# A change to a kernel

A Trainium2 kernel in Tile. Each change is traced through the code before it is run; then its result is given, and at the end why.

## The inputs

From the reference program:

~~~python
D_MODEL = 1024
BATCH = 1
SEQ = 256
DEPTH = 2
GRID_W = 64
CTX_LEN = 256
CHUNK = 64
GLA_HEADS = 4
GLA_DK = 64
GLA_DV = 128
GLA_GATE_RANK = 16
GLA_GATE_TAU = 16.0
ATT_Q_HEADS = 8
ATT_KV_HEADS = 2
ATT_HEAD_DIM = 64
ATT_GROUP = ATT_Q_HEADS // ATT_KV_HEADS
ROPE_AXIS_DIM = ATT_HEAD_DIM // 2
ROPE_THETA = 10000.0
Q_BLOCK = 128
HGRN_HEADS = 8
HGRN_DF = 128
HGRN_DV = D_MODEL // HGRN_HEADS
D_FF = ((8 * D_MODEL + 3 * 256 - 1) // (3 * 256)) * 256
EVEN_SIZES = (GLA_HEADS * GLA_DK, GLA_HEADS * GLA_DK, GLA_HEADS * GLA_DV, GLA_HEADS * GLA_DV, 2 * GLA_GATE_RANK,
              ATT_Q_HEADS * ATT_HEAD_DIM, ATT_KV_HEADS * ATT_HEAD_DIM, ATT_KV_HEADS * ATT_HEAD_DIM)
ODD_SIZES = (HGRN_HEADS * HGRN_DF,) * 3 + (HGRN_HEADS * HGRN_DV,) * 2
EVEN_MIX = GLA_HEADS * GLA_DV + ATT_Q_HEADS * ATT_HEAD_DIM
ODD_MIX = HGRN_HEADS * HGRN_DV
N_EVEN = (DEPTH + 1) // 2
N_ODD = DEPTH // 2
EPS = 1e-6
ADA_CHUNKS = 6
H_A = 8
Q_LORA = 256
KV_LORA = 128
NOPE_DIM = 64
def setup_inputs(seed=0):
    out = dict(first_inputs(seed))
    for name, value in second_inputs(seed + 1).items():
        if name != "x":
            out[name + "_2"] = value
    return out
def setup_inputs(seed=0):
    import zlib
    import numpy as np
    out = dict(_drawn_inputs(seed))
    spreads = {}
    factors = {'norm_post_mix': 3.748,
     'norm_pre_ffn': 3.39,
     'norm_post_ffn': 4.23,
     'gla_b_gate': 8.0,
     'gla_out_norm': 5.585,
     'att_q_norm': 8.0,
     'att_k_norm': 8.0,
     'hgrn_lower_bounds': 8.0,
     'hgrn_out_norm': 6.597,
     'norm1_g_2': 8.0,
     'norm2_g_2': 6.705,
     'mla_q_norm_g_2': 8.0,
     'mla_w_uq_2': 4.082,
     'mla_kv_norm_g_2': 8.0,
     'mla_qn_g_2': 8.0,
     'mla_kn_g_2': 8.0,
     's5_a_re_f_2': 64.0,
     's5_a_im_f_2': 59.496,
     's5_b_re_f_2': 64.0,
     's5_b_im_f_2': 64.0,
     's5_c_re_f_2': 64.0,
     's5_c_im_f_2': 64.0,
     's5_log_dt_f_2': 64.0,
     's5_a_re_b_2': 64.0,
     's5_a_im_b_2': 59.832,
     's5_b_re_b_2': 64.0,
     's5_b_im_b_2': 64.0,
     's5_c_re_b_2': 64.0,
     's5_c_im_b_2': 64.0,
     's5_log_dt_b_2': 64.0}
    for name, (base, spread) in spreads.items():
        noise = np.random.default_rng([zlib.crc32(name.encode()), seed]).standard_normal(out[name].shape)
        drawn = base * np.exp(spread * noise) if base else spread * noise
        out[name] = jnp.asarray(drawn.astype(out[name].dtype))
    for name, factor in factors.items():
        out[name] = (out[name] * factor).astype(out[name].dtype)
    return out
~~~

## The kernel

This version passes the check below. Parts that the changes do not touch are left out, as marked.

~~~python
from contextlib import ExitStack
import numpy as np
import concourse.bass as bass
import concourse.tile as tile
from concourse import mybir
F32 = mybir.dt.float32
F32R = mybir.dt.float32r
I32 = mybir.dt.int32
AF = mybir.ActivationFunctionType
ALU = mybir.AluOpType
AX = mybir.AxisListType
PSUM = bass.MemoryType.PSUM
P = 128
# ... lines 14 to 21 left out
PACK = (("cc1", (8, 2)), ("cc2", (8, 2)), ("ident", (128,)), ("selmod", (8,)), ("sel4", (1,)),
        ("hsel", (2,)), ("perm32", (128,)), ("perm16", (32,)), ("blk64", (128,)), ("gains1", (2, 4, 8)),
# ... lines 24 to 29 left out
def in_turn(streams):
    streams = list(streams)
    while streams:
        for g in list(streams):
            if next(g, True) is None:
                yield
            else:
                streams.remove(g)
class Squares:
    def __init__(self, K, N, kt, rows, tag):
        self.K, self.N, self.kt, self.rows, self.tag, self.k, self.ps = K, N, kt, rows, tag, 0, None
    def add(self, src):
# ... lines 42 to 45 left out
        sq = K.sm.tile([P, 512], F32, tag="sq", name=K.n("sq"), bufs=2)
        K.nc.scalar.activation(sq[:rows, :N], src, AF.Square)
        j = k % 4
        K.nc.tensor.matmul(self.ps[32 * j:32 * j + 32, :N], K.ones[:rows, :32], sq[:rows, :N], start=k < 4,
                           stop=k + 4 >= self.kt, skip_group_check=True)
    def rstd(self):
        K, nc, N = self.K, self.K.nc, self.N
        used = 32 * min(self.kt, 4)
        cp = K.sm.tile([P, 512], F32, tag="nt", name=K.n("cp"), bufs=3)
        nc.vector.tensor_copy(cp[:used, :N], self.ps[:used, :N])
        nt = N // P
        p2 = K.psum(self.tag)
        for t in range(nt):
            nc.tensor.matmul(p2[:, t:t + 1], cp[:used, t * P:(t + 1) * P], K.sel4[:used], start=True, stop=True)
        r = K.sm.tile([P, 4], F32, tag="rs", name=K.n("rs"))
        K.rstd_rows(p2[:, :nt], self.kt * self.rows, nt, r[:, :nt])
        bc = K.psum(self.tag)
        for t in range(nt):
            nc.tensor.matmul(bc[:, t * P:(t + 1) * P], r[:, t:t + 1].to_broadcast([P, P]), K.ident,
                             start=True, stop=True)
        return bc
class Kern:
    def __init__(self, tc, A, ctx, dbg=None):
# ... lines 69 to 72 left out
        self.wp = ep(name="wp", bufs=3)
        self.mp = ep(name="mp", bufs=2)
        self.dr = ep(name="dr", bufs=1, space=bass.MemoryType.DRAM)
        self.Xp = ep(name="Xp", bufs=2)
        self.sm = ep(name="sm", bufs=4)
        self.ps = ep(name="ps", bufs=1, space=PSUM)
# ... lines 79 to 89 left out
    def n(self, s):
        self.uid += 1
        return f"{s}_{self.uid}"
    BANKS = {"pm": 1, "pl": 3, "pa": 2, "pb": 2}
    def psum(self, tag):
        return self.ps.tile([P, 512], F32, tag=tag, name=self.n(tag), bufs=self.BANKS[tag])
# ... lines 96 to 112 left out
    def split(self, raw, nk, C, eng=0):
        nc = self.nc
        hi = self.wp.tile([P, nk, C], F32R, tag="hi", name=self.n("hi"), bufs=3)
# ... lines 116 to 120 left out
        mm = self.nc.tensor.matmul
# ... lines 122 to 127 left out
    def linear_fm(self, *a, **k):
        for _ in self.linear_steps(*a, **k):
            pass
    def linear_steps(self, Wd, X, N, consume, xoff=0, kx=0, first=0, tick=False, ends=False):
        nt, _, nk, M = Wd.shape
        ks = [(k, kx + k) for k in range(nk)]
        def weights(c):
            raw = self.wp.tile([P, nk, M], F32, tag="raw", name=self.n("raw"), bufs=4)
# ... lines 136 to 140 left out
        for c in range(tail):
# ... lines 142 to 151 left out
            yield
        if tail < nt:
            ws = [weights(c) for c in range(tail, nt)]
            pss = [self.psum("pl") for _ in ws]
# ... lines 156 to 159 left out
    def linear_tm(self, Wd, X, ntt, consume):
        mm = self.nc.tensor.matmul
        nch, parts, _, nk, C = Wd.shape
        last = parts * nk - 1
        for c in range(nch):
            pss = [self.psum(t) for t in ("pl", "pl", "pl", "pa")[:ntt]]
            for h in range(parts):
                raw = self.wp.tile([P, nk, C], F32, tag="raw", name=self.n("raw"), bufs=4)
# ... lines 168 to 189 left out
    def mods_group(self, s, W, l, g, out, b, pool, bufs):
        nc = self.nc
        ps = self.psum("pm")
        for k in range(KT):
            for h in range(2):
                raw = pool.tile([P, 1024], F32, tag="mraw", name=self.n("mraw"), bufs=bufs)
# ... lines 196 to 200 left out
        cp = self.sm.tile([P, 512], F32, tag="sq", name=self.n("modcp"), bufs=2)
        nc.scalar.copy(cp, ps)
        p2 = self.psum("pm")
        for q in range(4):
            nc.tensor.matmul(p2[:, q * 8:(q + 1) * 8], cp[:, q * P:(q + 1) * P], self.selmod, start=True, stop=True)
        nc.vector.tensor_tensor(
            out[:, :, 2 * g:2 * g + 2, :].rearrange("p v c (jl q) -> p v (c jl) q", q=4),
            p2[:, :32].rearrange("p (q v j) -> p v j q", q=4, v=2),
            b[:, 16 * g:16 * g + 16].rearrange("p (j q) -> p j q", q=4)[:, None, :, :].to_broadcast([P, 2, 4, 4]),
            ALU.add)
    def rstd_rows(self, ss_tok, n, width, out):
        v = self.nc.vector
        ms = self.sm.tile([P, width], F32, tag=f"ms{width}", name=self.n("ms"), bufs=3)
        v.tensor_scalar(ms, ss_tok, 1.0 / n, EPS, ALU.mult, ALU.add)
        y = self.sm.tile([P, width], F32, tag=f"ms{width}", name=self.n("ms"), bufs=3)
        v.tensor_scalar(y.bitcast(I32), ms.bitcast(I32), -0.5, float(0x5F3759DF), ALU.mult, ALU.add)
        t = self.sm.tile([P, width], F32, tag=f"ms{width}", name=self.n("ms"), bufs=3)
        for i in range(3):
            v.tensor_tensor(t, y, y, ALU.mult)
            v.scalar_tensor_tensor(t, t, -0.5, ms, ALU.mult, ALU.mult)
            v.scalar_tensor_tensor(out if i == 2 else y, t, 1.5, y, ALU.add, ALU.mult)
    def rms_bc(self, src, N, kt=KT, rows=P, tag="pa"):
# ... lines 223 to 226 left out
    def squares(self, segs):
        return [Squares(self, b - a, KT, P, tag) for (v, a, b), tag in zip(segs, ("pa", "pb"))]
    def vecA(self, scale, gain, tag):
        t = self.sm.tile([P, 2, KT], F32, tag="vecA", name=self.n("vecA"))
        self.nc.vector.scalar_tensor_tensor(t, scale, 1.0, gain[:, None, :].to_broadcast([P, 2, KT]),
                                            ALU.add, ALU.mult)
        return t
    def vecP(self, m, gain):
        t = self.sm.tile([P, 2, KT], F32, tag="vecA", name=self.n("vecP"))
        self.nc.vector.tensor_tensor(t, m, gain[:, None, :].to_broadcast([P, 2, KT]), ALU.mult)
# ... lines 237 to 241 left out
    def norm_tiles(self, N):
        return [self.Xp.tile([P, KT, N], F32R, tag="X", name=self.n("X")) for _ in range(2)]
# ... lines 244 to 252 left out
    def norm_parts(self, X, x, Av, shift, segs, accs):
        nc = self.nc
        hi, lo = X
        for (v, a, b), bc in zip(segs, [acc.rstd() for acc in accs]):
            n = b - a
            for k in range(KT):
                t = self.sm.tile([P, 512], F32, tag="nt", name=self.n("nt"), bufs=3)[:, :n]
# ... lines 260 to 267 left out
    def residual_rms(self, x, y, Pv, segs, accs):
        nc = self.nc
        new = self.squares(segs)
        for (v, a, b), bc, acc2 in zip(segs, [acc.rstd() for acc in accs], new):
            n = b - a
            for k in range(KT):
                t = self.sm.tile([P, 512], F32, tag="nt", name=self.n("nt"), bufs=3)[:, :n]
# ... lines 275 to 278 left out
    def gated_readout_rows(self, ps_o, h, gain, pool, ss):
        nc = self.nc
        sq = self.sm.tile([P, 512], F32, tag="sq", name=self.n("sq"), bufs=2)
        n = ps_o.shape[1]
        nc.scalar.activation(sq[:, :n], ps_o, AF.Square)
        for tt in range(n // P):
            nc.tensor.matmul(ss[:, 2 * tt + h:2 * tt + h + 1], sq[:, tt * P:(tt + 1) * P], self.ones[:, :1],
# ... lines 286 to 292 left out
    def even_mixer(self, X, mix):
        nc, A = self.nc, self.A
        mm = nc.tensor.matmul
# ... lines 296 to 300 left out
        zp = self.psum("pa")
        for tt in range(4):
            mm(zp[:32, tt * P:(tt + 1) * P], V[:, tt, 640:672], self.ident, start=True, stop=True)
# ... lines 304 to 309 left out
        for t in range(2):
            a = mix.tile([P, 2, 512], F32, tag="g4", name=self.n("gla_a"), bufs=8)
            ab = mix.tile([P, 2, 512], F32, tag="g4", name=self.n("gla_ab"), bufs=8)
            for d in range(2):
                lp = self.psum("pa")
# ... lines 315 to 323 left out
        K2 = [mix.tile([P, 2, 512], F32, tag="g4", name=self.n("K2"), bufs=8) for _ in range(2)]
        Q2 = [mix.tile([P, 2, 512], F32, tag="g4", name=self.n("Q2"), bufs=8) for _ in range(2)]
        qd = [mix.tile([P, 512], F32, tag="qd", name=self.n("qd"), bufs=2) for _ in range(2)]
# ... lines 327 to 329 left out
        ss = self.psum("pb")
        gains = self.even_gains
        def consume(i, ps, *_):
# ... lines 333 to 340 left out
            elif i < 9:
                sq = self.sm.tile([P, 512], F32, tag="sq", name=self.n("sq"), bufs=2)
                nc.scalar.activation(sq, ps, AF.Square)
                j = 8 if i == 4 else 2 * (i - 5)
                for tt in range(4):
                    mm(ss[:, 10 * tt + j:10 * tt + j + 2], sq[:, tt * P:(tt + 1) * P], self.hsel, start=True, stop=True)
# ... lines 347 to 352 left out
        tiles = self.linear_steps(A["ew_fm"], X, 512, consume)
        for _ in range(4):
            next(tiles)
        M = []
        gla = in_turn([self.gla(t, ga[t], K2[t], Q2[t], qd[t], V, sog, gains, M, mix) for t in range(2)])
        for _ in tiles:
            next(gla)
        M += [self.Xp.tile([P, KT, 512], F32R, tag="X", name=self.n("M")) for _ in range(2)]
        for _ in in_turn([gla, self.gqa(qa, kg, ss, V, M, mix)]):
# ... lines 362 to 368 left out
    def gla(self, t, a, K2, Q2, qd, V, sog, gains, M, mix):
        nc = self.nc
        mm = nc.tensor.matmul
# ... lines 372 to 376 left out
        for h in range(2):
            ps = self.psum("pa")
# ... lines 379 to 383 left out
        for lev in range(7):
# ... lines 385 to 392 left out
            for h in range(2):
                ps = self.psum("pa")
# ... lines 395 to 397 left out
                nc.vector.copy_predicated(S[:, h].rearrange("p (t i) -> p t i", t=4),
                                          self.masks[:, lev, None, :].to_broadcast([P, 4, P]),
# ... lines 400 to 402 left out
            t2 = mix.tile([P, 2, nb], F32, tag=f"tot{t}_{lev}", name=self.n("tot"))
# ... lines 404 to 406 left out
            yield
        S128 = g4("S128")
        for h in range(2):
            ps = self.psum("pa")
# ... lines 411 to 420 left out
        for h in range(2):
            ps = self.psum("pa")
# ... lines 423 to 429 left out
        yield
        ss = self.psum("pa")
        oS = []
        for h in range(2):
            po = self.psum("pa")
            vs = slice((2 * t + h) * P, (2 * t + h + 1) * P)
            for j in range(2):
                mm(po[:, 256:512], V[:, j, vs], S256[:, h, j * 256:(j + 1) * 256], start=j == 0, stop=False,
                   skip_group_check=True)
            for tt in (2, 3, 0, 1):
                o = po[:, tt * P:(tt + 1) * P]
# ... lines 441 to 443 left out
            self.dbg(f"gla_o{2 * t + h}", po)
            oS.append(self.gated_readout_rows(po, h, gains[:, 2:3], mix, ss))
        r = self.sm.tile([P, 8], F32, tag="rs16", name=self.n("rs"))
        self.rstd_rows(ss[:, :8], P, 8, r)
        for h in range(2):
            bc = self.psum("pa")
            for tt in range(4):
                mm(bc[:, tt * P:(tt + 1) * P], r[:, tt * 2 + h:tt * 2 + h + 1].to_broadcast([P, P]), self.ident,
# ... lines 452 to 460 left out
    def gqa(self, qa, kg, ss, V, M, mix):
        nc, A = self.nc, self.A
        mm = nc.tensor.matmul
        r = self.sm.tile([P, 4, 10], F32, tag="rs40", name=self.n("rs"), bufs=2)
        self.rstd_rows(ss[:, :40], 64, 40, r.rearrange("p t h -> p (t h)"))
        rq = self.sm.tile([P, 4, 10], F32, tag="rs40", name=self.n("rq"), bufs=2)
        nc.vector.tensor_scalar(rq, r, 0.125, None, ALU.mult)
        bc = self.psum("pb")
        for h in range(2):
            for tt in range(4):
                mm(bc[64 * h:64 * h + 64, tt * P:(tt + 1) * P], r[:, tt, 8 + h:9 + h].to_broadcast([P, 64]),
                   self.ident, start=True, stop=True, skip_group_check=True)
        nc.vector.tensor_tensor(kg, kg, bc, ALU.mult)
        kz = [mix.tile([P, 512], F32, tag=f"kz{h}", name=self.n("kz")) for h in range(2)]
        cs = mix.tile([P, 2, 256], F32, tag="rope", name=self.n("rope"))
        nc.sync.dma_start(cs, A["rope0"])
        def rope(x, outs):
            sw = self.psum("pb")
            mm(sw[:, :256], self.perm32, x, start=True, stop=True)
            t = self.sm.tile([P, 512], F32, tag="nt", name=self.n("nt"), bufs=3)
            nc.vector.tensor_tensor(t[:, :256], sw[:, :256], cs[:, 1], ALU.mult)
            nc.vector.tensor_tensor(x, x, cs[:, 0], ALU.mult)
            for o, rs in outs:
                nc.vector.tensor_tensor(o[rs], x[rs], t[rs, :256], ALU.add)
        for h in range(2):
            rs = slice(64 * h, 64 * h + 64)
            nc.gpsimd.memset(kz[h][64 - 64 * h:128 - 64 * h, :], 0.0)
            nc.gpsimd.tensor_copy(kz[h][rs, :256], kg[rs, :256])
        rope(kg[:, 256:512], [(kz[h][:, 256:512], slice(64 * h, 64 * h + 64)) for h in range(2)])
        for t in range(4):
            rope(qa[:, t, 256:512], [(qa[:, t, 256:512], slice(0, P))])
        yield
        def units():
            for t in range(4):
                yield from self.pair_units(
                    [(qa[:, t], kz[h], V, slice(512 + 64 * h, 576 + 64 * h),
                      lambda tt, t=t, h=h: rq[:, tt, 2 * t + h:2 * t + h + 1]) for h in range(2)],
                    lambda po, t=t: self.put_hl(po, M, 4 + t))
        yield from self.attend(units(), mix)
    def odd_mixer(self, X, mix):
# ... lines 501 to 523 left out
        def proj(p):
            al, ac, Kl, Kc, Q2 = g4("al"), g4("ac"), g4("Kl"), g4("Kc"), g4("Q2")
            q = mix.tile([P, 2, 256], F32, tag="q", name=self.n("q"), bufs=2)
            def consume(i, ps, *_):
                if i < 4:
                    h, d = i // 2, 1 - i % 2
                    hd = 2 * p + h
                    for neg in range(2):
                        s = self.sm.tile([P, 512], F32, tag="nt", name=self.n("sg"), bufs=3)
# ... lines 533 to 550 left out
        for p in range(2):
            for _ in self.hgrn_pair(p, *st.pop(p), V, sog, gain, mix):
                pass
            st[p + 2] = proj(p + 2)
        for _ in in_turn([self.hgrn_pair(p, *st.pop(p), V, sog, gain, mix) for p in (2, 3)]):
            pass
        self.dbg("hgrn_o", sog)
        M = [self.Xp.tile([P, KT, 256], F32R, tag="X", name=self.n("M")) for _ in range(2)]
# ... lines 559 to 562 left out
    def hgrn_pair(self, p, al, ac, Kl, Kc, Q2, q, V, sog, gain, mix):
        nc = self.nc
        mm = nc.tensor.matmul
# ... lines 566 to 571 left out
        ps = self.psum("pa")
# ... lines 573 to 581 left out
        for lev in range(8):
# ... lines 583 to 585 left out
            if lev < 7:
                KC = g2("KC").rearrange("p h n -> p (h n)")
                nc.scalar.copy(vw(KC, 0, [[2 * m, nb], [m, 2], [1, m]]), vw(Kl, 0, pat))
                ps = self.psum("pa")
# ... lines 590 to 592 left out
                nc.vector.copy_predicated(S.rearrange("p h (t i) -> p (h t) i", t=2),
                                          self.masks[:, lev, None, :].to_broadcast([P, 4, P]),
                                          ps.rearrange("p (t i) -> p t i", t=4))
                nc.vector.tensor_tensor(vw(Kl, 0, pat), vw(Kl, 0, pat), self.dyadic(m, DS, nb, tl, "k"), ALU.mult)
            else:
                S128 = g2("S128")
                ps = self.psum("pa")
# ... lines 600 to 616 left out
            yield
        ss = self.psum("pb")
        oS = []
        for h in range(2):
            ps = self.psum("pb")
# ... lines 622 to 628 left out
            po = self.psum("pa")
            vs = slice((2 * p + h) * P, (2 * p + h + 1) * P)
            for j in range(2):
                mm(po[:, :256], V[:, j, vs], S256[:, j * 256:(j + 1) * 256], start=j == 0, stop=False,
                   skip_group_check=True)
            for tt in range(2):
                ts = slice(tt * P, (tt + 1) * P)
                mm(po[:, ts], V[:, 2 + tt, vs], S[:, h, ts], start=False, stop=False, skip_group_check=True)
                mm(po[:, ts], V[:, 3 - tt, vs], S128[:, h, ts], start=False, stop=True, skip_group_check=True)
            oS.append(self.gated_readout_rows(po[:, :256], h, gain, mix, ss))
        r = self.sm.tile([P, 8], F32, tag="rs16", name=self.n("rs"))
        self.rstd_rows(ss[:, :4], P, 4, r[:, :4])
        for h in range(2):
            bc = self.psum("pb")
            for tt in range(2):
                mm(bc[:, tt * P:(tt + 1) * P], r[:, tt * 2 + h:tt * 2 + h + 1].to_broadcast([P, P]), self.ident,
# ... lines 645 to 648 left out
    def attend(self, units, mix):
        last = None
        for u in units:
# ... lines 652 to 655 left out
            yield
        self.attend_v(*last, mix)
    def attend_s(self, u, mix):
# ... lines 659 to 662 left out
        for tt in (2 * seg, 2 * seg + 1):
            ps = self.psum("pl")
            nc.tensor.matmul(ps[:, :nk], q[:, tt * P:(tt + 1) * P], k[:, :nk], start=True, stop=True)
            mx = self.sm.tile([P, 2], F32, tag="mx", name=self.n("mx"))
            nc.vector.tensor_reduce(mx[:, 0:1], ps[:, :nk], AX.X, ALU.max, negate=True)
            nc.vector.tensor_tensor(mx[:, 1:2], mx[:, 0:1], scale(tt), ALU.mult)
            Pm = mix.tile([P, 512], F32, tag="Pm", name=self.n("Pm"), bufs=4)
            sm = self.sm.tile([P, 2], F32, tag="smx", name=self.n("smx"))
            nc.scalar.activation(Pm[:, :nk], ps[:, :nk], AF.Exp, bias=mx[:, 1:2], scale=scale(tt),
                                 accum_out=sm[:, 0:1])
            nc.vector.reciprocal(sm[:, 1:2], sm[:, 0:1])
            nc.vector.tensor_scalar(Pm[:, :nk], Pm[:, :nk], sm[:, 1:2], None, ALU.mult)
            Ps.append(Pm)
        return Ps
    def attend_v(self, u, Ps, mix):
        nc = self.nc
        V, vcols, seg, o, after = u[2], u[3], u[4], u[6](), u[7]
        nk = (seg + 1) * 256
        for i in range(nk // 256):
            pt = self.psum("pl")
            for kk in range(2):
                for qt in range(2):
                    kb = 2 * i + kk
                    nc.tensor.transpose(pt[:, kk * 256 + qt * P:kk * 256 + qt * P + P],
                                        Ps[qt][:, kb * P:(kb + 1) * P], self.ident)
            PT = mix.tile([P, 512], F32, tag="PT", name=self.n("PT"), bufs=2)
            if i == 0:
                nc.scalar.copy(PT, pt)
            else:
                nc.vector.tensor_copy(PT, pt)
            for kk in range(2):
                kb = 2 * i + kk
                nc.tensor.matmul(o, V[:, kb, vcols], PT[:, kk * 256:(kk + 1) * 256], start=kb == 0,
                                 stop=kb == nk // P - 1, skip_group_check=True)
        if after is not None:
            after()
    def pair_units(self, heads, put, tag="pb"):
        hold = []
        def out(h, seg):
            if not hold:
                hold.append(self.psum(tag))
            return hold[0][64 * h:64 * h + 64, 256 * seg:256 * seg + 256]
        for h, (q, k, V, cols, scale) in enumerate(heads):
            for seg in range(2):
                yield (q, k, V, cols, seg, scale, lambda h=h, seg=seg: out(h, seg),
                       (lambda: put(hold[0])) if h == 1 and seg == 1 else None)
    def put_hl(self, src, M, i):
        nc = self.nc
        n = src.shape[1]
        nc.scalar.copy(M[0][:, i, :n], src)
        nc.vector.tensor_tensor(M[1][:, i, :n], src, f32(M[0][:, i, :n]), ALU.subtract)
    def scaled_hl(self, tiles, gain, bc, mix, tag):
        nc = self.nc
        kt = len(tiles)
        hi = mix.tile([P, kt, 512], F32R, tag=tag + "h", name=self.n(tag + "h"))
        lo = mix.tile([P, kt, 512], F32R, tag=tag + "l", name=self.n(tag + "l"))
        for k, t in enumerate(tiles):
            nc.vector.scalar_tensor_tensor(t, t, gain[:, k:k + 1], bc, ALU.mult, ALU.mult)
            nc.scalar.copy(hi[:, k], t)
            nc.vector.tensor_tensor(lo[:, k], t, f32(hi[:, k]), ALU.subtract)
        return hi, lo
    def mla_ret_mixer(self, X, mix):
        nc, A = self.nc, self.A
        mm = nc.tensor.matmul
        V2 = mix.tile([P, 4, 544], F32, tag="V2", name="V2")
        def put(c, tt, ps):
            nc.scalar.copy(V2[:, tt, c * 272:(c + 1) * 272], ps)
        gn = self.mla_gains
        cqs = [mix.tile([P, 512], F32, tag="cq", name=self.n("cq"), bufs=3) for _ in range(3)]
        def g8(name, rows=P):
            return mix.tile([rows, 4, 512], F32, tag="g8", name=self.n(name), bufs=5)
        rq, rk, srg = g8("rq"), g8("rk"), g8("srg")
        def consume(i, ps, *_):
            if i < 3:
                nc.scalar.copy(cqs[i], ps)
            elif i < 7:
                nc.scalar.copy(rq[:, i - 3], ps)
            elif i < 11:
                nc.scalar.mul(rk[:, i - 7], ps, 0.125)
            else:
                nc.scalar.activation(srg[:, i - 11], ps, AF.Silu)
        self.linear_fm(A["bw_fm"][:3], X, 512, consume)
        M = []
        mla = self.mla(cqs, V2, gn, M, mix)
        next(mla)
        self.linear_tm(A["bw_tm"], X, 4, put)
# ... lines 749 to 757 stand in the diff
        mm = nc.tensor.matmul
        bc = self.rms_bc(lambda k: cqs[k], 512, 2)
        cq = self.scaled_hl(cqs[:2], gn[:, 0:2], bc, mix, "cqn")
        bc = self.rms_bc(lambda k: cqs[2], 512, 1)
        ckv = self.scaled_hl(cqs[2:], gn[:, 2:3], bc, mix, "ckvn")
        Vm = mix.tile([P, 4, 512], F32, tag="Vm", name="Vm")
        raw = self.wp.tile([P, 1, 512], F32, tag="raw", name=self.n("raw"), bufs=4)
        nc.sync.dma_start(raw, A["mla_wv"])
        w = self.split(raw, 1, 512)
        for tt in range(4):
            ps = self.psum("pa")
            ts = slice(tt * P, (tt + 1) * P)
            mm(ps, ckv[0][:, 0, ts], w[0][:, 0], start=True, stop=False)
            mm(ps, ckv[0][:, 0, ts], w[1][:, 0], start=False, stop=False)
            mm(ps, ckv[1][:, 0, ts], w[0][:, 0], start=False, stop=True)
            nc.scalar.copy(Vm[:, tt], ps)
        yield
        kp = self.psum("pa")
        for tt in range(4):
            mm(kp[64:96, tt * P:(tt + 1) * P], V2[:, tt, 512:544], self.ident, start=True, stop=True,
               skip_group_check=True)
        sqk = [mix.tile([96, 512], F32, tag=f"sqk{i}", name=f"sqk{i}") for i in range(2)]
        for i in range(2):
            nc.scalar.activation(sqk[i][64:96], kp[64:96, :], AF.Square)
        krr = mix.tile([96, 512], F32, tag="krr", name="krr")
        cs = mix.tile([96, 2, 256], F32, tag="rope", name=self.n("rope"))
        nc.sync.dma_start(cs, A["rope1"])
        nc.scalar.activation(krr[64:96], kp[64:96, :], AF.Identity, scale=gn[64:96, 4:5])
        def rope(x):
            sw = self.psum("pa")
            mm(sw[64:96, :256], self.perm16[64:96, :], x[64:96], start=True, stop=True)
            t = self.sm.tile([P, 512], F32, tag="nt", name=self.n("nt"), bufs=3)
            nc.vector.tensor_tensor(t[64:96, :256], sw[64:96, :256], cs[64:96, 1], ALU.mult)
            nc.vector.tensor_tensor(x[64:96], x[64:96], cs[64:96, 0], ALU.mult)
            nc.vector.tensor_tensor(x[64:96], x[64:96], t[64:96, :256], ALU.add)
        rope(krr[:, 256:512])
# ... lines 794 to 800 stand in the diff
            rk_ = self.wp.tile([P, 1, 4 * 64], F32, tag="raw", name=self.n("raw"), bufs=4)
            nc.sync.dma_start(rk_, A["mla_wk"][g])
            wk = self.split(rk_, 1, 256)
            for j in range(4):
                ps = self.psum("pl")
                self.mm3(ps[:96, :], wq, cq, [(0, 0), (1, 1)], True, True, slice(96 * j, 96 * j + 96), slice(0, 512))
                sq = self.sm.tile([P, 512], F32, tag="sq", name=self.n("sq"), bufs=2)
                nc.scalar.activation(sq[:96], ps[:96, :], AF.Square)
                for tt in range(4):
                    mm(ss[:, 8 * tt + j:8 * tt + j + 1], sq[:96, tt * P:(tt + 1) * P], self.ones[:96, :1],
                       start=True, stop=True)
                nc.scalar.activation(q[:, j], ps[:96, :], AF.Identity, scale=gn[:96, 3:4])
                rope(q[:, j, 256:512])
                ps = self.psum("pl")
                self.mm3(ps[:64, :], wk, ckv, [(0, 0)], True, True, slice(64 * j, 64 * j + 64), slice(0, 512))
                nc.scalar.activation(sqk[j % 2][:64], ps[:64, :], AF.Square)
                for tt in range(4):
                    mm(ss[:, 8 * tt + 4 + j:8 * tt + 5 + j], sqk[j % 2][:, tt * P:(tt + 1) * P], self.ones[:96, :1],
                       start=True, stop=True)
                nc.scalar.activation(K[:64, j], ps[:64, :], AF.Identity, scale=gn[:64, 4:5])
            r = self.sm.tile([P, 4, 8], F32, tag="rs40", name=self.n("rs"), bufs=2)
            self.rstd_rows(ss[:, :32], 96, 32, r.rearrange("p t h -> p (t h)"))
            rs = self.sm.tile([P, 4, 4], F32, tag="rsq", name=self.n("rsq"), bufs=2)
            nc.vector.tensor_scalar(rs, r[:, :, 0:4], float(np.float32(96.0 ** -0.5)), None, ALU.mult)
            for j in range(4):
                bc = self.psum("pa")
                for tt in range(4):
                    mm(bc[:96, tt * P:(tt + 1) * P], r[:, tt, 4 + j:5 + j].to_broadcast([P, 96]), self.ident,
                       start=True, stop=True, skip_group_check=True)
                nc.vector.tensor_tensor(K[:64, j], K[:64, j], bc[:64, :], ALU.mult)
                nc.vector.tensor_tensor(K[64:96, j], krr[64:96], bc[64:96, :], ALU.mult)
            if g == 0:
                yield
            units = []
            for j2 in range(2):
                units += self.pair_units(
                    [(q[:, j], K[:, j], Vm, slice(256 * g + 64 * j, 256 * g + 64 * j + 64),
                      lambda tt, rs=rs, j=j: rs[:, tt, j:j + 1]) for j in (2 * j2, 2 * j2 + 1)],
                    lambda po, i=2 * g + j2: self.put_hl(po, M, i), "pa")
            yield from self.attend(units, mix)
    def retention(self, rq, rk, srg, V2, M, mix):
        nc, A = self.nc, self.A
        mm = nc.tensor.matmul
        raw = self.ret_lg
        x = mix.tile([P, 16], F32, tag="rt1", name="rt_x")
        nc.scalar.activation(x, raw, AF.Exp, scale=float(np.log(2.0)))
        lg = mix.tile([P, 16], F32, tag="rt2", name="rt_lg")
        nc.vector.tensor_scalar(lg, x, 1.0 / 14.0, 1.0 / 13.0, ALU.mult, ALU.add)
        for i in range(12, 0, -1):
            nc.vector.tensor_tensor(lg, lg, x, ALU.mult)
            nc.vector.tensor_scalar(lg, lg, 1.0 / i, None, ALU.add)
        nc.vector.scalar_tensor_tensor(lg, lg, -1.0, x, ALU.mult, ALU.mult)
        big = mix.tile([P, 16], F32, tag="rt3", name="rt_big")
        nc.scalar.activation(big, x, AF.Ln, scale=-1.0, bias=1.0)
        msk = mix.tile([P, 16], I32, tag="rt4", name="rt_msk")
        nc.vector.tensor_scalar(msk, x, 0.25, None, ALU.is_gt)
        nc.vector.copy_predicated(lg, msk, big)
        lgx = mix.tile([P, 2, 16], F32, tag="rt5", name="rt_lgx")
        nc.vector.tensor_scalar(lgx[:, 0], lg, 256.0, None, ALU.mult)
        nc.vector.tensor_scalar(lgx[:, 1], lg, -1.0, None, ALU.mult)
        dl = mix.tile([P, 3, 384], F32, tag="delta", name="delta")
# ... lines 862 to 868 stand in the diff
                xx = w[:, t, 256:512]
                sw = self.psum("pb")
                mm(sw[:, :256], self.perm32, xx, start=True, stop=True)
                tmp = self.sm.tile([P, 512], F32, tag="nt", name=self.n("nt"), bufs=3)
# ... lines 873 to 881 stand in the diff
                W = mix.tile([P, 2, 384], F32, tag="W", name=self.n("W"), bufs=2)
                W2 = mix.tile([P, 2, 384], F32, tag="W", name=self.n("W2"), bufs=2)
                f, b = slice(h, h + 1), slice(8 + h, 9 + h)
                nc.scalar.activation(W[:, 0], dl[:, 1], AF.Exp, scale=lg[:, f])
                nc.scalar.activation(W[:, 1], dl[:, 2], AF.Exp, scale=lg[:, b])
                nc.gpsimd.tensor_tensor(W[:, 0], W[:, 0], W[:, 1], ALU.mult)
                nc.scalar.activation(W2[:, 0], dl[:, 0], AF.Exp, scale=lg[:, f], bias=lgx[:, 0, f])
                nc.scalar.activation(W2[:, 1], dl[:, 0], AF.Exp, scale=lgx[:, 1, b], bias=lgx[:, 0, b])
                nc.gpsimd.tensor_tensor(W2[:, 0], W2[:, 0], W2[:, 1], ALU.add)
                for seg in range(2):
                    isl = slice(seg * 256, seg * 256 + 256)
                    o = po[r, isl]
                    jts = (0, 1) if seg == 0 else (2, 3, 0, 1)
                    for n, jp in enumerate((jts[i], jts[i + 1]) for i in range(0, len(jts), 2)):
                        ps = self.psum("pb")
                        for i, jt in enumerate(jp):
                            mm(ps[:, i * 256:(i + 1) * 256], rk[r, t, jt * P:(jt + 1) * P], rq[r, t, isl],
                               start=True, stop=True)
                        Sd = mix.tile([P, 2, 256], F32, tag="cq", name=self.n("Sd"), bufs=3)
                        w = W2 if seg == 1 and n == 1 else W
                        nc.vector.tensor_tensor(Sd, ps.rearrange("p (t i) -> p t i", t=2),
                                                vw(w, 128, [[-128, 2], [1, 256]]), ALU.mult)
# ... lines 904 to 927 stand in the diff
            self.put_hl(O[:, t], M, 4 + t)
    def s5_poles(self, pool, sc):
        nc, A = self.nc, self.A
        v, act = nc.vector, nc.scalar.activation
        cnt = [0]
        def t(dt=F32):
            cnt[0] += 1
            return pool.tile([P, 128], dt, tag=f"pp{cnt[0]}", name=self.n("pp"))
        def tt(a, b, op, out=None):
            o = t() if out is None else out
            v.tensor_tensor(o, a, b, op)
            return o
        def ts(a, s1, s2, o1, o2=ALU.bypass, out=None):
            o = t() if out is None else out
            v.tensor_scalar(o, a, s1, s2, o1, o2) if s2 is not None else v.tensor_scalar(o, a, s1, None, o1)
            return o
        par = pool.tile([P, 3, 128], F32, tag="par", name="s5par")
        nc.sync.dma_start(par, A["s5_par"])
        are, aim, ldt = par[:, 0], par[:, 1], par[:, 2]
        dt = ldt
        act(dt, ldt, AF.Exp)
        x = tt(dt, are, ALU.mult)
        y = tt(dt, aim, ALU.mult)
        e = t()
        act(e, x, AF.Exp)
        em = ts(x, 1.0 / 10, 1.0, ALU.mult, ALU.add)
        for i in range(9, 1, -1):
            tt(em, x, ALU.mult, em)
            ts(em, 1.0 / i, 1.0, ALU.mult, ALU.add, em)
        tt(em, x, ALU.mult, em)
        em2 = ts(e, -1.0, None, ALU.add)
        x2 = tt(x, x, ALU.mult)
        msk = t(I32)
        v.tensor_scalar(msk, x2, 0.09, None, ALU.is_gt)
        v.copy_predicated(em, msk, em2)
        k = ts(y, float(np.float32(1 / (2 * np.pi))), None, ALU.mult, out=x2)
        ts(k, 12582912.0, None, ALU.add, out=k)
        ts(k, -12582912.0, None, ALU.add, out=k)
        c1 = 6.28125
        c2 = float((np.float32(2 * np.pi - c1).view(np.int32) & np.int32(~0xFFF)).view(np.float32))
        c3 = float(np.float32(2 * np.pi - c1 - c2))
        for c in (c1, c2, c3):
            v.scalar_tensor_tensor(y, k, -c, y, ALU.mult, ALU.add)
        ts(y, 3.1415925, -3.1415925, ALU.min, ALU.max, y)
        sn, s2 = em2, t()
        act(sn, y, AF.Sin)
        act(s2, y, AF.Sin, scale=0.5)
        cm = tt(s2, s2, ALU.mult, s2)
        ts(cm, -2.0, None, ALU.mult, out=cm)
        co = ts(cm, 1.0, None, ALU.add, out=y)
        PG = pool.tile([P, 4, 9, 128], F32, tag="PG", name="PG")
        PW, G = [PG[:, i] for i in range(2)], [PG[:, 2 + i] for i in range(2)]
        tt(e, co, ALU.mult, PW[0][:, 1])
        tt(e, sn, ALU.mult, PW[1][:, 1])
        nr = tt(em, co, ALU.mult, em)
        tt(nr, cm, ALU.add, nr)
        ni = PW[1][:, 1]
        den = tt(are, are, ALU.mult, x)
        d2 = tt(aim, aim, ALU.mult, e)
        tt(den, d2, ALU.add, den)
        v.reciprocal(den, den)
        ph = [t(), t()]
        tt(nr, are, ALU.mult, ph[0])
        tt(ni, aim, ALU.mult, d2)
        tt(ph[0], d2, ALU.add, ph[0])
        tt(ph[0], den, ALU.mult, ph[0])
        tt(ni, are, ALU.mult, ph[1])
        tt(nr, aim, ALU.mult, d2)
        tt(ph[1], d2, ALU.subtract, ph[1])
        tt(ph[1], den, ALU.mult, ph[1])
        for i in range(2):
            v.memset(PW[i][:, 0], 1.0 - i)
        tm = pool.tile([P, 9, 128], F32, tag="tm", name="s5tm")
        def cmul(out, a, b, n):
            bb = [z[:, None, :].to_broadcast([P, n, 128]) for z in b]
            w = tm[:, :n]
            v.tensor_tensor(out[0], a[0], bb[0], ALU.mult)
            v.tensor_tensor(w, a[1], bb[1], ALU.mult)
            v.tensor_tensor(out[0], out[0], w, ALU.subtract)
            v.tensor_tensor(out[1], a[0], bb[1], ALU.mult)
# ... lines 1008 to 1012 left out
        lo, hi = slice(0, 64), slice(64, 128)
# ... lines 1014 to 1029 left out
    def s5_weights(self, pool, sc):
# ... lines 1031 to 1034 left out
        for ch in range(16):
# ... lines 1036 to 1038 left out
            BB, CA, CB = (w[:, o:o + 128].rearrange("p (d g h) -> p d g h", d=2, g=4) for o in (160, 288, 416))
            Dd = w[:, 544:560]
            kp = self.psum("pb")
            for d in range(2):
# ... lines 1043 to 1045 left out
                bs = [x[:, d, :4, None, :].to_broadcast([P, 4, 8, 16]) for x in (BA, BB)]
                Wt = [pool.tile([P, 4, 8, 16], F32, tag="Wt", name=self.n("Wt"), bufs=2) for _ in range(2)]
# ... lines 1048 to 1050 left out
                ps = self.psum("pa")
                for g in range(4):
                    nc.tensor.transpose(ps[:, g * P:(g + 1) * P], Wt[0][:, g].rearrange("p s h -> p (s h)"),
                                        self.ident)
# ... lines 1055 to 1059 left out
                cs = [x[:, d, :, None, :].to_broadcast([P, 4, 9, 16]) for x in (CA, CB)]
                Ec = [pool.tile([P, 4, 9, 16], F32, tag="Ec", name=self.n("Ec"), bufs=3) for _ in range(2)]
                for i in range(2):
                    nc.gpsimd.tensor_tensor(Ec[i], ff[i], cs[i], ALU.mult)
# ... lines 1064 to 1072 left out
                if d == 0:
                    yield
# ... lines 1075 to 1081 left out
            yield
    def s5_u(self, x, Av, shift, segs, sc, accs):
# ... lines 1084 to 1088 left out
        for (v, a, b), bc in zip(segs, bcs):
            for k in range(KT):
                t = self.sm.tile([P, 512], F32, tag="nt", name=self.n("nt"), bufs=3)[:, :b - a]
# ... lines 1092 to 1101 left out
    def s5(self, U, sc, wpool, mix):
        nc = self.nc
        mm = nc.tensor.matmul
# ... lines 1105 to 1113 left out
        py = [self.psum(t) for t in ("pl", "pl", "pl", "pb")]
        lo, hi = slice(0, 64), slice(64, 128)
        for q in range(16):
            w = weights(sc["wv"][q].rearrange("p g d n -> p g (d n)"), "wv")
            ps = self.psum("pa")
# ... lines 1119 to 1122 left out
            VT = self.sm.tile([P, 512], F32, tag="sq", name=self.n("VT"), bufs=2)
            nc.scalar.copy(VT, ps)
            ps = self.psum("pb")
            for i in range(2):
                for d in range(2):
                    nc.tensor.transpose(ps[:, (2 * d + i) * P:(2 * d + i + 1) * P],
                                        VT[:, (2 * i + d) * P:(2 * i + d + 1) * P], self.ident)
# ... lines 1130 to 1132 left out
            w = self.wp.tile([P, 8, 128], F32, tag="raw", name=self.n("wT"), bufs=4)
# ... lines 1134 to 1158 left out
        for i, (tt, (g0, g1)) in enumerate(zip(both, ((0, 18), (18, 64)))):
# ... lines 1160 to 1180 left out
        M = [self.Xp.tile([P, KT, LAT], F32R, tag="X", name=self.n("M")) for _ in range(2)]
        for hf in range(2):
            for b in range(2):
                ps = self.psum("pa")
                for t in range(4):
                    nc.tensor.transpose(ps[:, t * P:(t + 1) * P],
                                        G[:, 4 * b + t, 8 * hf:8 * hf + 8].rearrange("p q h -> p (q h)"), self.ident)
# ... lines 1188 to 1197 left out
    def ffn(self, X, N, Wu, Wd, kind, y, pool, hbufs=12, after=None, between=None):
# ... lines 1199 to 1201 left out
        for b, wd in enumerate(Wd):
# ... lines 1203 to 1205 left out
            def consume(i, ps, *_):
                if kind == "swiglu":
                    if i % 2 == 0:
                        s = self.sm.tile([P, 512], F32, tag="nt", name=self.n("sg"), bufs=3)
# ... lines 1210 to 1214 left out
                else:
                    s = self.sm.tile([P, 512], F32, tag="nt", name=self.n("sg"), bufs=3)
# ... lines 1217 to 1236 left out
def body(tc, A, out, dbg=None):
    with ExitStack() as ctx:
# ... lines 1239 to 1257 left out
        with tc.tile_pool(name="mix0", bufs=1) as mix:
            M = K.even_mixer(X, mix)
# ... lines 1260 to 1284 left out
        with tc.tile_pool(name="mix1", bufs=1) as mix:
# ... lines 1286 to 1288 left out
            M = K.odd_mixer(X, mix)
        with tc.tile_pool(name="in2", bufs=1) as xp:
# ... lines 1291 to 1295 left out
            with tc.tile_pool(name="ffn1", bufs=1) as fp:
# ... lines 1297 to 1306 left out
                accc = Squares(K, CTX, KT, P, "pb")
# ... lines 1308 to 1324 left out
def second(K, tc, xd, s2, sc, m0, X, out):
    nc, A = K.nc, K.A
    g = K.gains2
    with tc.tile_pool(name="mix2", bufs=1) as mix:
        M = K.mla_ret_mixer(X, mix)
        K.dbg("M2", M[0])
    with tc.tile_pool(name="s5w", bufs=1) as wpool:
# ... lines 1332 to 1359 left out
        with tc.tile_pool(name="mix3", bufs=1) as mix:
            M = K.s5(U, sc, wpool, mix)
    with tc.tile_pool(name="ffn3", bufs=1) as fp:
# ... lines 1363 to 1366 left out
        def glu(i, ps, *_):
            if i % 2 == 0:
                sg = K.sm.tile([P, 512], F32, tag="nt", name=K.n("sg"), bufs=3)
# ... lines 1370 to 1382 left out
        def after(k, *_):
# ... lines 1384 to 1390 left out
def _tiles(W, cols=None, rows=None):
    W = np.asarray(W)
    if rows is not None:
        W = W[rows]
    if cols is not None:
        W = W[:, cols]
# ... lines 1397 to 1400 left out
def prep(i):
    f = np.float32
    A = {}
    A["ident"] = np.eye(P, dtype=f)
# ... lines 1405 to 1415 left out
    A["hsel"] = hs
# ... lines 1417 to 1428 left out
    W = np.asarray(i["even_w_in"])[0]
# ... lines 1430 to 1453 left out
    W = np.asarray(i["odd_w_in"])[0]
# ... lines 1455 to 1476 left out
    W = np.asarray(i["w_in_2"])[0]
# ... lines 1478 to 1507 left out
    get = lambda n: np.stack([np.asarray(i[f"s5_{n}_{d}_2"])[0] for d in "fb"])
# ... lines 1509 to 1535 left out
    A["pack"] = np.concatenate([A.pop(n).reshape(P, -1) for n, _ in PACK], 1)
# ... lines 1537 to 1549 left out
~~~

## The check

Each version is built for the chip and then run in the instruction-level simulator with its race detector on. The run must end, and the outputs must be finite and agree with the reference within bounds. A version can fail by a data race, a semaphore race, a deadlock, NaN or inf, wrong values, a read of memory that it has not written, or a refusal by the build. The simulator fills memory that was never written with NaN and refuses most reads of bytes that still belong to an earlier tile. Tile gives a tile its slot at its first write; tiles of one tag take their slots in the order in which the code first writes them, while other ready work may be reordered; a deadlock over slots is found when the kernel is built.

## Change 1, to the kernel above

~~~diff
--- before.py
+++ after.py
@@ -749,9 +749,8 @@
         next(mla)
         self.linear_fm(A["bw_fm"][3:], X, 512, consume, first=3)
         M += [self.Xp.tile([P, KT, 512], F32R, tag="X", name=self.n("M")) for _ in range(2)]
-        for _ in mla:
+        for _ in in_turn([mla, self.retention(rq, rk, srg, V2, M, mix)]):
             pass
-        self.retention(rq, rk, srg, V2, M, mix)
         return M
     def mla(self, cqs, V2, gn, M, mix):
         nc, A = self.nc, self.A
@@ -794,7 +793,7 @@
         for g in range(2):
             q = mix.tile([96, 4, 512], F32, tag="g8", name=self.n("q"), bufs=5)
             K = mix.tile([96, 4, 512], F32, tag="g8", name=self.n("K"), bufs=5)
-            ss = self.psum("pm")
+            ss = self.psum("pa")
             rq_ = self.wp.tile([P, 2, 4 * 96], F32, tag="raw", name=self.n("raw"), bufs=4)
             nc.sync.dma_start(rq_, A["mla_wq"][g])
             wq = self.split(rq_, 2, 384)
@@ -862,7 +861,7 @@
         nc.sync.dma_start(dl[:, 0], A["delta"])
         nc.scalar.activation(dl[:, 1], dl[:, 0], AF.Relu)
         nc.scalar.activation(dl[:, 2], dl[:, 0], AF.Relu, scale=-1.0)
-        cs = mix.tile([P, 2, 256], F32, tag="rope", name=self.n("rope"))
+        cs = mix.tile([P, 2, 256], F32, tag="rope_r", name=self.n("rope"))
         nc.sync.dma_start(cs, A["rope2"])
         for w in (rq, rk):
             for t in range(4):
@@ -873,9 +872,10 @@
                 nc.vector.tensor_tensor(tmp[:, :256], sw[:, :256], cs[:, 1], ALU.mult)
                 nc.vector.tensor_tensor(xx, xx, cs[:, 0], ALU.mult)
                 nc.vector.tensor_tensor(xx, xx, tmp[:, :256], ALU.add)
+        yield
         O = rq
         for t in range(4):
-            po = self.psum("pb")
+            po = self.psum("pm")
             for hh in range(2):
                 h = 2 * t + hh
                 r = slice(64 * hh, 64 * hh + 64)
@@ -904,24 +904,23 @@
                         for i, jt in enumerate(jp):
                             mm(o, V2[:, jt, 64 * h:64 * h + 64], Sd[:, i], start=n == 0 and i == 0,
                                stop=2 * n + i == len(jts) - 1, skip_group_check=True)
+                        yield
             nc.scalar.copy(O[:, t], po)
             mean = self.psum("pb")
             mm(mean, self.blk64, O[:, t], start=True, stop=True)
             nc.vector.tensor_tensor(O[:, t], O[:, t], mean, ALU.subtract)
-        p2 = self.psum("pb")
-        for t in range(4):
             sq = self.sm.tile([P, 512], F32, tag="sq", name=self.n("sq"), bufs=2)
             nc.scalar.activation(sq, O[:, t], AF.Square)
+            p2 = self.psum("pb")
             for tt in range(4):
-                mm(p2[:, tt * 8 + 2 * t:tt * 8 + 2 * t + 2], sq[:, tt * P:(tt + 1) * P], self.hsel, start=True, stop=True)
-        r = self.sm.tile([P, 4, 8], F32, tag="rs40", name=self.n("rs"), bufs=2)
-        self.rstd_rows(p2[:, :32], 64, 32, r.rearrange("p t h -> p (t h)"))
-        for t in range(4):
+                mm(p2[:, 2 * tt:2 * tt + 2], sq[:, tt * P:(tt + 1) * P], self.hsel, start=True, stop=True)
+            rs = self.sm.tile([P, 8], F32, tag="rs16", name=self.n("rs"))
+            self.rstd_rows(p2[:, :8], 64, 8, rs)
             bc = self.psum("pb")
             for h in range(2):
                 for tt in range(4):
                     mm(bc[64 * h:64 * h + 64, tt * P:(tt + 1) * P],
-                       r[:, tt, 2 * t + h:2 * t + h + 1].to_broadcast([P, 64]), self.ident, start=True, stop=True,
+                       rs[:, 2 * tt + h:2 * tt + h + 1].to_broadcast([P, 64]), self.ident, start=True, stop=True,
                        skip_group_check=True)
             nc.vector.tensor_tensor(O[:, t], O[:, t], bc, ALU.mult)
             nc.gpsimd.tensor_tensor(O[:, t], O[:, t], srg[:, t], ALU.mult)
~~~

### Trace

1. The hunks, in order.
 - Hunk 1: `mla_ret_mixer` drives `mla` and `retention` through `in_turn` instead of one after the other.
 - Hunk 2: in `mla`, `ss` moves from tag `pm` (1 bank) to `pa` (2 banks).
 - Hunk 3: retention's `cs` moves from tag `rope` to a new tag `rope_r`, [P, 2, 256] F32, 2048 bytes per partition.
 - Hunk 4: a `yield` after the rotation makes `retention` a generator; `po` moves from `pb` to `pm`.
 - Hunk 5: a `yield` in the `n, jp` loop. Squares, `p2`, rstd and `bc` become per-`t`, with `rs` [P, 8] under `rs16` replacing `r` [P, 4, 8] under `rs40`. `p2` columns change from `tt*8+2t` to `2*tt`.

2. Is the generator run at all, and to its end? The old plain call is gone, and `in_turn` receives `self.retention(...)`. `next(g, True) is None` holds for a bare yield; exhaustion gives True and removes the stream. `mla` has already been advanced to its `if g == 0: yield`. It then yields once per unit: 2 pairs x 2 heads x 2 segments = 8 per `g`, 16 in all. `retention` yields once after the rotation, then per `t`: 2 heads x (1 + 2) = 6, so 1 + 24 = 25. `mla` drops out first and the loop drains the rest. Both streams are emitted completely before `return M`.

3. Do late-bound names break under interleaving? `mla`'s unit tuples hold `q[:, j]` and `K[:, j]` as values; `rs=rs, j=j` and `i=2 * g + j2` are bound as defaults, and each `pair_units` call has its own `hold`. In `retention`, `r` is the partition slice and is no longer rebound; `rs`, `bc` and `w` are locals of one generator. The streams share no Python variable except `M`, whose columns are disjoint: `put_hl(po, M, i)` with i in 0..3, and `put_hl(O[:, t], M, 4 + t)`. Nothing is bound too late.

4. Tag `pa`, 2 banks. Can `ss` be one live bank too many? For `g = 0` the nearest earlier users are `kp` (last read by the `krr` activation) and the `sw` of `rope(krr...)`. At j = 0, `mm(ss[:, 8 * tt + j...` is written before `rope(q[:, j, 256:512])` writes its `sw`, so the first-write order is ss, sw. Live: ss plus one sw = 2. At j = 1 the next `sw` takes the bank whose reader was `nc.vector.tensor_tensor(t[64:96, :256], sw...`; that read does not need a later `pa` tile. The case j = 3 is the same. `rstd_rows(ss[:, :32]...)` ends `ss`, then the four `bc` go one at a time.

5. For `g = 1` the question is whether attention's `po` is still held. `hold` is filled by `attend_v` of a pair's first unit and consumed by `after()` at its h = 1, seg = 1. `attend` ends with `self.attend_v(*last, mix)`, which closes the second pair before `g = 1` starts. Live again: ss plus one sw. `retention` uses `pb` and `pm`, never `pa`, so interleaving adds nothing to this tag.

6. Tag `pm`, 1 bank. `po` for t = 0 is held across six yields. Does `mla` need `pm` in between? Its only `pm` line was the `ss` of hunk 2, now gone, and `attend` uses `pl`. For t = 1, the first write waits on `nc.scalar.copy(O[:, t], po)` of t = 0, which depends only on earlier matmuls. No cycle; t = 3 behaves alike.

7. Tag `pb`, 2 banks. Within one t: each `ps` is read by the `Sd` multiply, then `mean` by the subtract, `p2` by `rstd_rows`, `bc` by the multiply. Each reader precedes the next-but-one allocation, and `mla`'s `pair_units` passes `"pa"`. The former long-lived `p2` no longer stands across the loop. This one is lighter than before.

8. Shared SBUF tags. `nt` (3) and `sq` (2) are used by both streams, but each tile is written and finished with no yield between, so at most one is live per tag at a switch. `cq` (3): the three `cqs` tiles are last touched in `scaled_hl`, before the second `yield`, so `Sd` finds them released. Of the two streams, only `mla` now uses `rs40`. `Pm` (4) and `PT` (2) are attention's alone, with two units of two `Pm` in flight as the code writes them.

9. Tag `g8`, 5 slots. `q` and `K` of g = 0 are first written before `linear_fm(A["bw_fm"][3:]...)` writes rq, rk, srg: five tiles. At g = 1 in code order, rq, rk and srg are still live because retention is midway. `q` and `K` need two slots, and those of g = 0 are past their last read, the final `attend_s` of `g = 0`. Whether slots rotate or come from a free pool, the first two slots come back first.

10. Tag `rope`. `mla`'s `cs` is read again in `g = 1`, after retention's first trip loads its table. Under one shared one-slot tag that would be a cycle; `tag="rope_r"` gives retention its own slot, so the order closes. The growth is 2048 bytes; the pool totals depend on omitted lines, so no sum can be formed.

11. Does the per-`t` rstd keep the values? `mm(p2[:, 2 * tt:2 * tt + 2], ..., self.hsel` fills columns 0..7 for tt = 0..3, each with start and stop. `rstd_rows(p2[:, :8], 64, 8, rs)` reads exactly those columns; width 8 uses tag `ms8`, three tiles as before. `rs[:, 2 * tt + h:2 * tt + h + 1]` picks head h of token block tt, the same number the old `r[:, tt, 2 * t + h]` held. For tt = 3, h = 1 that is column 7, in range. No unwritten column is read.

12. Is `O = rq` overwritten early? `O[:, t]` is written by the copy after both heads of t have read `rq[r, t, isl]`; other t use other columns. The removed second loop's square now follows the subtract in the same t, and `srg[:, t]` is complete from `linear_fm`.

13. Accumulation in `po`: the start of segment 1 clears the bank's bits on the head's two quadrants, where the Trainium skill's PSUM page says data is kept. Segment 0 of that head has stopped by then, and the other head lies in other quadrants. Interleaved `mla` matmuls go to other banks, and two live tiles never share one. `ss` likewise consists of single start-stop matmuls and shares no bank with the row-64 `sw` matmul, which is a different live tile.

14. Operands: DVE and ScalarE read PSUM; the `gpsimd` lines touch only SBUF (`O`, `srg`, `W`). Semaphores come from the framework, and no manual wait was added or removed.

15. Weighing: the riskiest new access is `ss` in `pa` beside rope's `sw`, at exactly two live banks of two; it is closed by `attend_v(*last, mix)` ending the previous `po` and by `rstd_rows(ss[:, :32]...)` preceding `bc`. Next is the shared rope table, closed by `rope_r`. No fault is found; what remains is space, 2 KiB more with an unseen total. The forecast is a pass.

Verdict before the run: it passes the check (chance of passing: 90 in 100).

### Result

The version passed the check.

## Why change 1 passed

A near version deadlocked:

~~~text
DeadlockException: Deadlock detected!
Tile mraw_2966_16320 (needed by I-16321, InstDMACopy from kernel.py::196) is waiting for a slot of tag 'mraw' of pool 'mp' (bufs=2); all of that tag's slots are held by mraw_2964_16312, mraw_2965_16316.
Tile rope_2553_14569 (needed by I-14570, InstDMACopy from kernel.py::865) is waiting for a slot of tag 'rope' of pool 'mix2' (bufs=1); all of that tag's slots are held by rope_2454_13861.
Tile W_2624_14786 (needed by I-14788, InstActivation from kernel.py::885) is waiting for a slot of tag 'W' of pool 'mix2' (bufs=2); all of that tag's slots are held by W2_2583_14651, W_2582_14650.
[cut]
~~~

From that version to this one:

~~~diff
--- before.py
+++ after.py
@@ -794,5 +794,5 @@
             q = mix.tile([96, 4, 512], F32, tag="g8", name=self.n("q"), bufs=5)
             K = mix.tile([96, 4, 512], F32, tag="g8", name=self.n("K"), bufs=5)
-            ss = self.psum("pm")
+            ss = self.psum("pa")
             rq_ = self.wp.tile([P, 2, 4 * 96], F32, tag="raw", name=self.n("raw"), bufs=4)
             nc.sync.dma_start(rq_, A["mla_wq"][g])
@@ -862,5 +862,5 @@
         nc.scalar.activation(dl[:, 1], dl[:, 0], AF.Relu)
         nc.scalar.activation(dl[:, 2], dl[:, 0], AF.Relu, scale=-1.0)
-        cs = mix.tile([P, 2, 256], F32, tag="rope", name=self.n("rope"))
+        cs = mix.tile([P, 2, 256], F32, tag="rope_r", name=self.n("rope"))
         nc.sync.dma_start(cs, A["rope2"])
         for w in (rq, rk):
~~~

The place that could most easily have broken is retention's rope table. With the two streams in turn, retention emits `nc.sync.dma_start(cs, A["rope2"])` during the attention of `mla`'s first `g` trip, while `mla` has yet to read its own table in `rope(q[:, j, 256:512])` for `g = 1`. The line `tag="rope_r"` gives retention a separate slot, so its load waits for no later read.

The near version differs in two lines: it used `tag="rope"`, one slot, and it kept `ss` in `pm`. The printed part of its message names the rope pair: `rope_2553_14569` waits while `rope_2454_13861` holds the only slot.

The return path is likely the `nt` tag. Retention's `tmp` tiles are first written before `mla`'s `t` tiles of `g = 1`, and `tmp` needs the new `cs`. Tile keeps that order, so `mla` cannot reach its last read of the old `cs`. The `ss` line likely closes a second path: `ss` of `g = 1` shares the one `pm` bank with retention's `po`, which is freed only after products of the rotated `rq` and `rk`. The run does not separate the two paths, but both start from the shared rope slot. `W_2624_14786` waits behind `W_2582_14650` and `W2_2583_14651`, likely because their `Sd` products need the rotated `rq` and `rk`; `mraw` is likely downstream too.

The rule comes from the code and the message: a one-slot tag cannot be handed on when its holder's last read waits behind the new tile's users. In the earlier kernel `for _ in mla:` finished before `self.retention` began.

On a chip. No chip run of this version is shown, and a pass in the simulator leaves that open.

The trace in hindsight. Step 10 decided it: it named the cycle that a shared one-slot `rope` tag would make, and the near run shows it. It did not name the path back, likely the order of first writes in `nt`, which step 8 treats only as a count of live tiles.

Step 3 is false in "share no Python variable except `M`": `V2` and `mix` are passed to both generators. `mla` reads `V2` for `kp` before the interleaving, and retention only reads it, so nothing breaks.

Steps 2 and 8 rest on left-out lines of `attend` for the count of 16 and for two units in flight. The pass settles the open doubt about space in steps 10 and 15.

To carry over. When two Tile generators that ran one after the other are interleaved, check each one-slot tag that both use: if the first stream reads its tile again after the second stream's first write, follow the other shared tags' order of first writes for a path back.
